# A change to a kernel

A Trainium2 kernel in raw Bass. Each change is traced through the code before it is run; then its result is given, and at the end why.

## The inputs

From the reference program:

~~~python
D_MODEL = 1024
BATCH = 1
SEQ = 256
DEPTH = 2
D_MIX = D_MODEL
DIFF_HEADS = 4
DIFF_QK_DIM = D_MIX // 16
DIFF_V_DIM = 2 * DIFF_QK_DIM
RET_HEADS = 4
RET_K_DIM = D_MIX // 16
RET_V_DIM = D_MIX // 8
D_FF = ((8 * D_MODEL // 3 + 255) // 256) * 256
Q_BLOCK = 128
RET_CHUNK = 128
NORM_EPS = 1e-6
HALF_STEP = 0.5
LAMBDA_INIT_STD = 0.1
DIFF_QK_W = DIFF_HEADS * 2 * DIFF_QK_DIM
DIFF_V_W = DIFF_HEADS * DIFF_V_DIM
RET_QK_W = RET_HEADS * RET_K_DIM
RET_V_W = RET_HEADS * RET_V_DIM
IN_COLS = 2 * DIFF_QK_W + DIFF_V_W + 2 * RET_QK_W + 2 * RET_V_W
OUT_ROWS = DIFF_V_W + RET_V_W
kernel_name = 'hymba_diffattn_retention_macaron'
_drawn_inputs = setup_inputs
def setup_inputs(seed: int = 0) -> dict:
    key = jax.random.key(seed)
    ks = jax.random.split(key, 20)
    f32 = jnp.float32
    def normal(k, shape, scale):
        return jax.random.normal(k, shape, f32) * scale
    def gain(k, shape):
        return 1.0 + 0.02 * jax.random.normal(k, shape, f32)
    return {
        'x': normal(ks[0], (BATCH, SEQ, D_MODEL), 1.0),
        'norm_ffn1': gain(ks[1], (DEPTH, D_MODEL)),
        'w1_gate': normal(ks[2], (DEPTH, D_MODEL, D_FF), D_MODEL ** -0.5),
        'w1_up': normal(ks[3], (DEPTH, D_MODEL, D_FF), D_MODEL ** -0.5),
        'w1_down': normal(ks[4], (DEPTH, D_FF, D_MODEL), D_FF ** -0.5),
        'norm_mix': gain(ks[5], (DEPTH, D_MODEL)),
        'w_in': normal(ks[6], (DEPTH, D_MODEL, IN_COLS), D_MODEL ** -0.5),
        'lambda_q1': normal(ks[7], (DEPTH, DIFF_QK_DIM), LAMBDA_INIT_STD),
        'lambda_k1': normal(ks[8], (DEPTH, DIFF_QK_DIM), LAMBDA_INIT_STD),
        'lambda_q2': normal(ks[9], (DEPTH, DIFF_QK_DIM), LAMBDA_INIT_STD),
        'lambda_k2': normal(ks[10], (DEPTH, DIFF_QK_DIM), LAMBDA_INIT_STD),
        'diff_subln': gain(ks[11], (DEPTH, DIFF_V_DIM)),
        'w_out': normal(ks[12], (DEPTH, OUT_ROWS, D_MODEL), OUT_ROWS ** -0.5),
        'norm_ffn2': gain(ks[13], (DEPTH, D_MODEL)),
        'w2_gate': normal(ks[14], (DEPTH, D_MODEL, D_FF), D_MODEL ** -0.5),
        'w2_up': normal(ks[15], (DEPTH, D_MODEL, D_FF), D_MODEL ** -0.5),
        'w2_down': normal(ks[16], (DEPTH, D_FF, D_MODEL), D_FF ** -0.5),
        'norm_final': gain(ks[17], (D_MODEL,)),
    }
def setup_inputs(seed=0):
    import zlib
    import numpy as np
    out = dict(_drawn_inputs(seed))
    spreads = {}
    factors = {'norm_ffn1': 3.58,
     'lambda_q2': 4.459,
     'diff_subln': 13.26,
     'norm_ffn2': 5.569,
     'norm_final': 8.251}
    for name, (base, spread) in spreads.items():
        noise = np.random.default_rng([zlib.crc32(name.encode()), seed]).standard_normal(out[name].shape)
        drawn = base * np.exp(spread * noise) if base else spread * noise
        out[name] = __import__('jax').numpy.asarray(drawn.astype(out[name].dtype))
    for name, factor in factors.items():
        out[name] = (out[name] * factor).astype(out[name].dtype)
    return out
~~~

## The kernel

This version passes the check below. Parts that the changes do not touch are left out, as marked.

~~~python
from contextlib import ExitStack
import numpy as np
import concourse.bass as bass
from concourse import mybir
F32 = mybir.dt.float32
F32R = mybir.dt.float32r
BF16 = mybir.dt.bfloat16
ALU = mybir.AluOpType
ACT = mybir.ActivationFunctionType
P = 128
D, SEQ, DEPTH = 1024, 256, 2
TT = SEQ // P
KT = D // P
F = ((8 * D // 3 + 255) // 256) * 256
CH = 256
STEPS = F // CH
HEADS = 4
QK = D // 16
V = 2 * QK
EPS = 1e-6
MASKED = -3.0e38
SCALE = QK ** -0.5
PIECE = 2048
RAW, SLOTS = 3, 6
AHEAD = 2
FFN_PIECES = 3 * STEPS
PROJ = 6
MIX_PIECES = 2 * (PROJ - 1) + 4 + 4
MIX0 = FFN_PIECES
FFN2 = MIX0 + MIX_PIECES
LP = FFN2 + FFN_PIECES
assert LP % SLOTS == 0 and STEPS % 2 == 1
LOOPED = (STEPS - 3) // 2
W0 = 2 * (PROJ - 1) + 4
SLOPES = [2.0 ** (-8.0 * (h + 1) / HEADS) for h in range(HEADS)]
LOG_DECAY = [float(np.log(1.0 - 2.0 ** (-5.0 - h))) for h in range(HEADS)]
LAM_INIT = [0.8 - 0.6 * float(np.exp(-0.3 * l)) for l in range(DEPTH)]
def build(nc, x_in, norm_ffn1, w1_gate, w1_up, w1_down, norm_mix, w_in, lam_q1, lam_k1, lam_q2, lam_k2,
          subln, w_out, norm_ffn2, w2_gate, w2_up, w2_down, norm_final, out):
    ctx = ExitStack()
    with ctx:
        def sb(name, shape, dt=F32):
            return ctx.enter_context(nc.sbuf_tensor(name, shape, dt))
        def sem(name):
            return ctx.enter_context(nc.semaphore(name))
# ... lines 46 to 52 left out
        aT_hi = sb("aT_hi", [P, 4, SEQ], F32R)
        aT_lo = sb("aT_lo", [P, 4, SEQ], F32R)
# ... lines 55 to 57 left out
        hidden = hid[:, 512:1024].rearrange("p (t n) -> p t n", t=TT)
# ... lines 59 to 62 left out
        qT = sb("qT", [P, HEADS, SEQ])
        kT = sb("kT", [P, HEADS, SEQ])
        rT = sb("rT", [P, 4, SEQ])
        bias8 = sb("bias8", [P, HEADS, SEQ])
        decay = sb("decay", [P, HEADS, SEQ])
        ident = sb("ident", [P, P])
        lams = qT[:, 0:2, :].rearrange("p a (b n) -> p (a b) n", b=2)
        gsub2 = sb("gsub2", [P, DEPTH, V])
        gsub = sb("gsub", [P, V])
        st = sb("st", [P, 64])
        ssq, rstd, tmp = st[:, 0:2], st[:, 2:4], st[:, 4:8]
        neg_half = st[:, 8:12]
        lam_dot, lam_exp, neg_init, neg_lam = st[:, 12:16], st[:, 16:20], st[:, 20:22], st[:, 22:23]
# ... lines 76 to 80 left out
        def z(h, c, a, b):
            o = ((h % 2) * 2 + c) * 384
            return wide[:, :, :].rearrange("p t n -> p (t n)")[:, o + a:o + b]
        def probsT(h, a, b):
            t = (qT, kT)[h % 2]
            return t[:, 2 * (h // 2):2 * (h // 2) + 2, :].rearrange("p a n -> p (a n)")[:, a:b]
        def retT(h, a, b):
            t = hid[:, :] if h < 2 else rqk[:, :, :].rearrange("p t n -> p (t n)")
            return t[:, (h % 2) * 384 + a:(h % 2) * 384 + b]
        acc = [ctx.enter_context(nc.psum_tensor(f"acc{i}", [P, 512], F32)) for i in range(4)]
        gu = [ctx.enter_context(nc.psum_tensor(f"gu{i}", [P, 512], F32)) for i in range(2)]
        tp = [ctx.enter_context(nc.psum_tensor(f"tp{i}", [P, 512], F32)) for i in range(2)]
# ... lines 93 to 99 left out
        slot_free = sem("slot_free")
        acc_ready, x_new, xg_ready, sq_done, rstd_done, xT_psum, xT_hi_done, xT_lo_done = (
            sem(n) for n in ("acc_ready", "x_new", "xg_ready", "sq_done", "rstd_done", "xT_psum", "xT_hi_done", "xT_lo_done"))
        rstd_tmp, normed = sem("rstd_tmp"), sem("normed")
        gu_ready, silu_done, hidden_done, hT_psum, hT_hi_done, hT_lo_done = (
            sem(n) for n in ("gu_ready", "silu_done", "hidden_done", "hT_psum", "hT_hi_done", "hT_lo_done"))
        proj_ready, proj_read = sem("proj_ready"), sem("proj_read")
        qkT_psum, qkT_done = sem("qkT_psum"), sem("qkT_done")
        scores_ready, max_done, negmax_done, exp_done, rec_steps, probs_part, probs_done = (
            sem(n) for n in ("scores_ready", "max_done", "negmax_done", "exp_done", "rec_steps", "probs_part", "probs_done"))
        probsT_psum, probsT_done, pv_ready, o_sq_done, o_rstd_done, o_done = (
            sem(n) for n in ("probsT_psum", "probsT_done", "pv_ready", "o_sq_done", "o_rstd_done", "o_done"))
        ret_ready, retT_done, ro_ready, ro_sq_done, ro_rstd_done, ro_done = (
# ... lines 113 to 117 left out
        PHASES = 3
        @block.sync
        def _(sp):
            sp.sem_inc(lo_done, RAW)
            sp.dma_start(x[:, 0, :], x_in[0, 0:P, :]).then_inc(x_loaded[0], 16)
            def load(layer, it, pos, srcs, n=PIECE):
                sp.wait_ge(lo_done, LP * layer + SLOTS * it + pos + 1)
                dst = raw[:, pos % RAW, 0:n]
                for half, src in enumerate(srcs):
                    if len(srcs[0].shape) == 3 and srcs[0].shape[1] == 4:
                        d = dst.rearrange("p (k g n) -> p k g n", k=4, g=2)[:, :, half, :]
                    else:
                        d = dst[:, half * n // 2:(half + 1) * n // 2]
                        if len(src.shape) == 3:
                            d = d.rearrange("p (k n) -> p k n", k=src.shape[1])
                    sp.dma_start(d, src).then_inc(raw_loaded[pos % RAW], 16)
            def ffn(layer, base, wg, wu, wd):
                def load_gu(it, pos, j):
                    for h in range(2):
                        rows = [w[layer, h * 512:(h + 1) * 512, bass.ds(j * CH, CH)].rearrange("(k p) n -> p k n", p=P)
                                for w in (wg, wu)]
                        load(layer, it, base + pos + h, rows)
                def load_down(it, pos, j):
                    load(layer, it, base + pos, [wd[layer, bass.ds(j * CH + k * P, P), :] for k in range(2)])
                load_gu(0, 0, 0)
                load_gu(0, 2, 1)
                load_down(0, 4, 0)
                with sp.Fori(0, LOOPED) as it:
                    for u in range(2):
                        load_gu(it, 5 + 3 * u, 2 * it + 2 + u)
                        load_down(it, 7 + 3 * u, 2 * it + 1 + u)
                e = FFN_PIECES - 4
                load_gu(0, e, STEPS - 1)
                load_down(0, e + 2, STEPS - 2)
                load_down(0, e + 3, STEPS - 1)
# ... lines 153 to 172 left out
        def _(pool):
            def load_gain(src):
                pool.dma_start(gain[:, :], src.partition_broadcast(P)).then_inc(gain_loaded, 16)
            def entry(q, tt):
                pool.wait_ge(sq_done, TT * q + tt + 1)
                nc.gpsimd.tensor_scalar(tmp[:, tt:tt + 1], ssq[:, tt:tt + 1], 1.0 / D, EPS, ALU.mult, ALU.add).then_inc(rstd_tmp, 1)
                pool.wait_ge(rstd_tmp, TT * q + tt + 1)
                nc.gpsimd.tensor_tensor(rstd[:, tt:tt + 1], tmp[:, tt:tt + 1], neg_half[:, 0:1], ALU.pow).then_inc(rstd_done, 1)
            def head_factor(layer, i, when, count, done):
                fs = slice(4 * i, 4 * i + 4)
                pool.wait_ge(when, count)
                nc.gpsimd.tensor_scalar(h_tmp[:, fs], h_ssq[:, fs], 1.0 / V, EPS, ALU.mult, ALU.add).then_inc(head_tmp, 1)
                pool.wait_ge(head_tmp, 4 * layer + i + 1)
                nc.gpsimd.tensor_tensor(h_rstd[:, fs], h_tmp[:, fs], neg_half, ALU.pow).then_inc(done, 1)
            nc.gpsimd.memset(ident[:, :], 0.0).then_inc(pool_steps, 1)
            nc.gpsimd.memset(neg_half, -0.5).then_inc(pool_steps, 1)
            pool.wait_ge(pool_steps, 2)
            nc.gpsimd.affine_select(out=ident[:, :], in_=ident[:, :], compare_op=ALU.not_equal, fill=1.0, base=0,
                                    pattern=[[-1, P]], channel_multiplier=1).then_inc(consts_made, 1)
            nc.gpsimd.iota(decay[:, :, :], pattern=[[0, HEADS], [1, SEQ]], base=0, channel_multiplier=-1,
                           allow_small_or_imprecise_dtypes=True).then_inc(pool_steps, 1)
            for i, lam in enumerate((lam_q1, lam_k1, lam_q2, lam_k2)):
                pool.dma_start(lams[:, i, :], lam.rearrange("l n -> (l n)").partition_broadcast(P)).then_inc(lam_loaded, 16)
            pool.dma_start(gsub2[:, :, :].rearrange("p l n -> p (l n)"),
                           subln.rearrange("l n -> (l n)").partition_broadcast(P)).then_inc(lam_loaded, 16)
            for l in range(DEPTH):
                nc.gpsimd.memset(neg_init[:, l:l + 1], -LAM_INIT[l]).then_inc(pool_steps, 1)
            for tt in range(TT):
                entry(0, tt)
            nc.gpsimd.iota(bias8[:, :, :], pattern=[[0, HEADS], [-1, SEQ]], base=P, channel_multiplier=1,
                           allow_small_or_imprecise_dtypes=True).then_inc(pool_steps, 1)
            pool.wait_ge(pool_steps, 4 + DEPTH)
            for h in range(HEADS):
                nc.gpsimd.tensor_scalar(bias8[:, h, :], bias8[:, h, :], -SLOPES[h] / SCALE, None, ALU.mult).then_inc(pool_steps, 1)
            pool.wait_ge(decay_exp, HEADS)
            nc.gpsimd.tensor_scalar(decay[:, :, :], decay[:, :, :], SCALE, None, ALU.mult).then_inc(pool_steps, 1)
            pool.wait_ge(pool_steps, 5 + HEADS + DEPTH)
            nc.gpsimd.affine_select(out=bias8[:, :, :], in_=bias8[:, :, :], compare_op=ALU.is_ge, fill=MASKED, base=P,
                                    pattern=[[0, HEADS], [-1, SEQ]], channel_multiplier=1).then_inc(consts_made, 1)
            nc.gpsimd.affine_select(out=decay[:, :, :], in_=decay[:, :, :], compare_op=ALU.is_ge, fill=0.0, base=0,
                                    pattern=[[0, HEADS], [1, SEQ]], channel_multiplier=-1).then_inc(consts_made, 1)
            def next_gain(q, src):
                pool.wait_ge(xg_ready, 4 * q + 4)
                load_gain(src)
            def mixer_and_ffn2_entry(layer):
                for tt in range(TT):
                    entry(3 * layer + 1, tt)
                next_gain(3 * layer + 1, norm_ffn2[layer, :])
                for pair in range(2):
                    head_factor(layer, pair, o_sq_done, 2 * layer + pair + 1, o_rstd_done)
                for tt in range(TT):
                    head_factor(layer, 2 + tt, ro_sq_done, 2 * layer + tt + 1, ro_rstd_done)
                for tt in range(TT):
                    entry(3 * layer + 2, tt)
            next_gain(0, norm_mix[0, :])
            mixer_and_ffn2_entry(0)
            if DEPTH > 1:
                with pool.Fori(1, DEPTH) as layer:
                    next_gain(3 * layer - 1, norm_ffn1[layer, :])
                    for tt in range(TT):
                        entry(3 * layer, tt)
                    next_gain(3 * layer, norm_mix[layer, :])
                    mixer_and_ffn2_entry(layer)
            next_gain(3 * DEPTH - 1, norm_final[:])
            for tt in range(TT):
                entry(3 * DEPTH, tt)
        @block.scalar
        def _(act):
            def split_hi(layer, pos, it=0, n=PIECE):
                act.wait_ge(raw_loaded[pos % RAW], 32 * (LP // RAW * layer + 2 * it + pos // RAW + 1))
                act.wait_ge(slot_free, LP * layer + SLOTS * it + pos + 1)
                nc.scalar.activation(w_hi[:, pos % SLOTS, 0:n], raw[:, pos % RAW, 0:n], ACT.Copy).then_inc(hi_done, 1)
            def ahead(layer, pos, some=range(AHEAD)):
                for p_ in some:
                    split_hi(layer, pos + p_)
            def ahead_after(layer, f, some):
                if f == 0:
                    ahead(layer, MIX0, some)
                else:
                    with act.If(layer < DEPTH - 1):
                        ahead(layer, LP, some)
            def squares(q, tt):
                if isinstance(q, int) and q == 0:
                    act.wait_ge(x_loaded[tt], 16)
                else:
                    act.wait_ge(x_new, 4 * (q - 1) + 2 * tt + 2)
                nc.scalar.activation(junk.bitcast(BF16)[:, tt * D:(tt + 1) * D], x[:, tt, :], ACT.Square, accum_out=ssq[:, tt:tt + 1]).then_inc(sq_done, 1)
            def xT_parts(q, tt):
                for half in range(2):
                    act.wait_ge(xT_psum, 4 * q + 2 * tt + half + 1)
                    nc.scalar.activation(xT_hi[:, 4 * half:4 * half + 4, tt * P:(tt + 1) * P],
                                         tp[half][:, :].rearrange("p (k n) -> p k n", k=4), ACT.Copy).then_inc(xT_hi_done, 1)
            def enter(q):
                for tt in range(TT):
                    xT_parts(q, tt)
                    squares(q, tt)
            def ffn(layer, f, base):
                s0 = STEPS * (2 * layer + f)
                def silu(s_, tt, it, pos):
                    if tt == 0:
                        act.wait_ge(gu_ready, s_ + 1)
                    else:
                        act.wait_ge(slot_free, SLOTS + LP * layer + SLOTS * it + base + pos + 1)
                    nc.scalar.activation(silu_g[:, tt, :], gu[tt][:, 0:CH], ACT.Silu, scale=rstd[:, tt:tt + 1]).then_inc(silu_done, 1)
                def hidden_hi(e, par, tt):
                    act.wait_ge(hT_psum, e + 1)
                    nc.scalar.activation(aT_hi[:, 2 * par:2 * par + 2, tt * P:(tt + 1) * P],
                                         tp[tt][:, 0:CH].rearrange("p (k n) -> p k n", k=2), ACT.Copy).then_inc(hT_hi_done, 1)
                def step(s_, par, it, pos, nxt):
                    silu(s_, 0, it, pos)
                    nxt(0)
                    silu(s_, 1, it, pos)
                    hidden_hi(2 * s_, par, 0)
                    nxt(1)
                    hidden_hi(2 * s_ + 1, par, 1)
                    nxt(2)
                def pieces(it, *lots):
                    return lambda i: None if lots[i] is None else split_hi(layer, base + lots[i], it)
                def last_lots(i):
                    if i == 0:
                        split_hi(layer, base + FFN_PIECES - 1)
                        ahead_after(layer, f, [0])
                    elif i == 1:
                        ahead_after(layer, f, [1])
                split_hi(layer, base + 2)
                act.wait_ge(rstd_done, TT * (3 * layer + 2 * f) + TT)
                step(s0, 0, 0, 1, pieces(0, 3, 4, None))
                step(s0 + 1, 1, 0, 3, pieces(0, 5, 6, 7))
                with act.Fori(0, LOOPED) as it:
                    for u in range(2):
                        p_ = 8 + 3 * u
                        step(s0 + 2 * it + 2 + u, u, it, 6 + 3 * u, pieces(it, p_, p_ + 1, p_ + 2))
                step(s0 + STEPS - 1, 0, 0, FFN_PIECES - 3, last_lots)
            def head_squares(n, src, done):
                dst, half = h_ssq[:, 4 * n:4 * n + 4], n % 2
                for i in range(4):
                    ins = nc.scalar.activation(junk[:, (4 * half + i) * P:(4 * half + i + 1) * P], src[:, i * P:(i + 1) * P], ACT.Square, accum_out=dst[:, i:i + 1])
                ins.then_inc(done, 1)
            def mixer(layer):
                def read_proj(c, tt, dst, func=ACT.Copy):
                    if tt == 0:
                        act.wait_ge(proj_ready, PROJ * layer + c + 1)
                    else:
                        act.wait_ge(slot_free, SLOTS + LP * layer + MIX0 + (2 * c + 2 if c < PROJ - 1 else W0))
                    nc.scalar.activation(dst, gu[tt][:, :], func, scale=rstd[:, tt:tt + 1]).then_inc(proj_read, 1)
                def exps(h):
                    act.wait_ge(negmax_done, HEADS * layer + h + 1)
                    for t, (a, b) in enumerate(((0, 256), (256, 384))):
                        for c in range(2):
                            i = (h % 2) * 4 + 2 * t + c
                            ins = nc.scalar.activation(z(h, c, a, b), z(h, c, a, b), ACT.Exp, bias=nmx[:, i:i + 1],
                                                       accum_out=sums[:, i:i + 1])
                    ins.then_inc(exp_done, 1)
                def read_probsT(h):
                    act.wait_ge(probsT_psum, HEADS * layer + h + 1)
                    nc.scalar.activation(probsT(h, 0, 384), tp[h % 2][:, 0:384], ACT.Copy).then_inc(probsT_done, 1)
                def mixed_hi(n, dst, src):
                    act.wait_ge(mT_psum, 4 * layer + n + 1)
                    nc.scalar.activation(dst, src[:, :].rearrange("p (k n) -> p k n", k=4), ACT.Copy).then_inc(mT_hi_done, 1)
                def prep(pos, n=PIECE):
                    split_hi(layer, MIX0 + pos, 0, n)
                act.wait_ge(rstd_done, TT * (3 * layer + 1) + TT)
                prep(2)
                for c, dst in enumerate((dq_dk[:, :, 0:512], dq_dk[:, :, 512:1024], dv[:, :, :])):
                    for tt in range(TT):
                        prep(2 * c + 3 + tt)
                        read_proj(c, tt, dst[:, tt, :])
                act.wait_ge(lam_steps, 2 * DEPTH)
                own = bass.ds(2 * layer, 2)
                nc.scalar.activation(lam_exp[:, own], lam_dot[:, own], ACT.Exp).then_inc(lam_exped, 1)
# ... lines 343 to 352 left out
                prep(13, PIECE // 2)
                act.wait_ge(pv_ready, 2 * layer + 1)
                head_squares(0, gu[1], o_sq_done)
                read_probsT(2)
                read_probsT(3)
                prep(14)
                read_proj(5, 0, gate[:, 0, :], ACT.Silu)
                act.wait_ge(pv_ready, 2 * layer + 2)
                head_squares(1, acc[0], o_sq_done)
                for tt in range(TT):
                    act.wait_ge(o_rstd_done, 2 * layer + tt + 1)
                    act.wait_ge(ro_ready, 2 * layer + tt + 1)
                    head_squares(2 + tt, tp[tt], ro_sq_done)
# ... lines 366 to 396 left out
        def _(dve):
            def split_lo(layer, pos, it=0, n=PIECE):
                dve.wait_ge(hi_done, LP * layer + SLOTS * it + pos + 1)
                nc.vector.tensor_tensor(w_lo[:, pos % SLOTS, 0:n], raw[:, pos % RAW, 0:n],
                                        w_hi[:, pos % SLOTS, 0:n].bitcast(F32), ALU.subtract).then_inc(lo_done, 1)
            def ahead(layer, pos, some=range(AHEAD)):
                for p_ in some:
                    split_lo(layer, pos + p_)
            def ahead_after(layer, f, some):
                if f == 0:
                    ahead(layer, MIX0, some)
                else:
                    with dve.If(layer < DEPTH - 1):
                        ahead(layer, LP, some)
            def lo_of(dst, src, hi, done):
                nc.vector.tensor_tensor(dst, src, hi.bitcast(F32), ALU.subtract).then_inc(done, 1)
            def residual(q, tt, factor, used):
                if factor is None:
                    dve.wait_ge(x_loaded[tt], 16)
                    dve.wait_ge(gain0_loaded, 16)
                else:
                    dve.wait_ge(gain_loaded, 16 * q)
                for half in range(2):
                    cols = slice(half * 512, (half + 1) * 512)
                    if factor is not None:
                        if (tt, half) != (1, 1):
                            dve.wait_ge(acc_ready, 3 * (q - 1) + 2 * tt + half + 1)
                        else:
                            dve.wait_ge(slot_free, SLOTS + used)
                        nc.vector.scalar_tensor_tensor(x[:, tt, cols], acc[2 * tt + half][:, :], factor, x[:, tt, cols],
                                                       ALU.mult, ALU.add).then_inc(x_new, 1)
                        dve.wait_ge(x_new, 4 * (q - 1) + 2 * tt + half + 1)
                    nc.vector.tensor_tensor(wide[:, tt, cols], x[:, tt, cols], gain[:, cols], ALU.mult).then_inc(xg_ready, 1)
            def xT_parts(q, tt):
                for half in range(2):
                    dve.wait_ge(xT_hi_done, 4 * q + 2 * tt + half + 1)
                    ks = slice(4 * half, 4 * half + 4)
                    lo_of(xT_lo[:, ks, tt * P:(tt + 1) * P], tp[half][:, :].rearrange("p (k n) -> p k n", k=4),
                          xT_hi[:, ks, tt * P:(tt + 1) * P], xT_lo_done)
            def enter(q, factor, used):
                for tt in range(TT):
                    residual(q, tt, factor, used)
                    xT_parts(q, tt)
            def ffn(layer, f, base):
                e0 = 2 * STEPS * (2 * layer + f)
                def hide(e, tt):
                    dve.wait_ge(silu_done, e + 1)
                    nc.vector.scalar_tensor_tensor(hidden[:, tt, :], gu[tt][:, CH:2 * CH], rstd[:, tt:tt + 1], silu_g[:, tt, :],
                                                   ALU.mult, ALU.mult).then_inc(hidden_done, 1)
                def hidden_lo(e, par, tt):
                    dve.wait_ge(hT_hi_done, e + 1)
                    ks = slice(2 * par, 2 * par + 2)
                    lo_of(aT_lo[:, ks, tt * P:(tt + 1) * P], tp[tt][:, 0:CH].rearrange("p (k n) -> p k n", k=2),
                          aT_hi[:, ks, tt * P:(tt + 1) * P], hT_lo_done)
                def step(e, par, it, nxt):
                    hide(e, 0)
                    nxt(0)
                    hide(e + 1, 1)
                    hidden_lo(e, par, 0)
                    nxt(1)
                    hidden_lo(e + 1, par, 1)
                    nxt(2)
                def pieces(it, *lots):
                    return lambda i: None if lots[i] is None else split_lo(layer, base + lots[i], it)
                def last_lots(i):
                    if i == 0:
                        split_lo(layer, base + FFN_PIECES - 1)
                        ahead_after(layer, f, [0])
                    elif i == 1:
                        ahead_after(layer, f, [1])
                split_lo(layer, base + 2)
                step(e0, 0, 0, pieces(0, 3, 4, None))
                step(e0 + 2, 1, 0, pieces(0, 5, 6, 7))
                with dve.Fori(0, LOOPED) as it:
                    for u in range(2):
                        p_ = 8 + 3 * u
                        step(e0 + 4 * it + 4 + 2 * u, u, it, pieces(it, p_, p_ + 1, p_ + 2))
                step(e0 + 2 * (STEPS - 1), 0, 0, last_lots)
            def mixer(layer):
                def prep(pos, n=PIECE):
                    split_lo(layer, MIX0 + pos, 0, n)
                def read_qkT(n, dst):
                    dve.wait_ge(qkT_psum, 6 * layer + n + 1)
                    nc.vector.tensor_copy(dst, tp[n % 2][:, :].rearrange("p (k n) -> p k n", k=4)).then_inc(qkT_done, 1)
                def biased_max(h):
# ... lines 482 to 492 left out
                    dve.wait_ge(max_done, 4 * (HEADS * layer + h + 1))
                    nc.vector.tensor_scalar(nmx[:, hs], mx[:, hs], -1.0, None, ALU.mult).then_inc(negmax_done, 1)
                def probs(h):
                    hs = slice((h % 2) * 4, (h % 2) * 4 + 4)
# ... lines 497 to 500 left out
                    odd = rec[:, (h % 2) * 4 + 1:(h % 2) * 4 + 4:2]
                    nc.vector.tensor_scalar(odd, odd, neg_lam, None, ALU.mult).then_inc(rec_steps, 1)
                    for t, (a, b) in enumerate(((0, 256), (256, 384))):
                        i = (h % 2) * 4 + 2 * t
                        nc.vector.tensor_scalar(z(h, 0, a, b), z(h, 0, a, b), rec[:, i:i + 1], None, ALU.mult).then_inc(probs_part, 1)
                    dve.wait_ge(rec_steps, 2 * g + 2)
                    for t, (a, b) in enumerate(((0, 256), (256, 384))):
                        i = (h % 2) * 4 + 2 * t + 1
                        dve.wait_ge(probs_part, 2 * g + t + 1)
                        nc.vector.scalar_tensor_tensor(z(h, 0, a, b), z(h, 1, a, b), rec[:, i:i + 1], z(h, 0, a, b),
                                                       ALU.mult, ALU.add).then_inc(probs_done, 1)
                def diff_norm(pair, src):
                    dve.wait_ge(o_rstd_done, 2 * layer + pair + 1)
                    for t in range(TT):
                        for hh in range(2):
                            i = 2 * t + hh
                            ins = nc.vector.scalar_tensor_tensor(
                                dv[:, t, (2 * pair + hh) * V:(2 * pair + hh + 1) * V], src[:, i * V:(i + 1) * V],
                                h_rstd[:, 4 * pair + i:4 * pair + i + 1], gsub[:, :], ALU.mult, ALU.mult)
                    ins.then_inc(o_done, 1)
                def mixed_lo(n, dst, hi, src):
                    dve.wait_ge(mT_hi_done, 4 * layer + n + 1)
                    lo_of(dst, src[:, :].rearrange("p (k n) -> p k n", k=4), hi, mT_lo_done)
# ... lines 524 to 600 left out
            for tt in range(TT):
                dve.wait_ge(rstd_done, TT * q + tt + 1)
                dve.wait_ge(xg_ready, 4 * q + 2 * tt + 2)
                for half in range(2):
                    cols = slice(half * 512, (half + 1) * 512)
                    nc.vector.tensor_scalar(x[:, tt, cols], wide[:, tt, cols], rstd[:, tt:tt + 1], None, ALU.mult).then_inc(normed, 1)
        @block.tensor
        def _(pe):
            def three(out_, s_hi, s_lo, m_hi, m_lo, first, last):
                nc.tensor.matmul(out_, s_hi, m_hi, start=first, stop=False)
                nc.tensor.matmul(out_, s_hi, m_lo, start=False, stop=False)
                return nc.tensor.matmul(out_, s_lo, m_hi, start=False, stop=last)
            def piece_ready(layer, pos, it=0):
                pe.wait_ge(lo_done, LP * layer + SLOTS * it + pos + 1 + RAW)
            def enter_T(q, tt):
                for half in range(2):
                    pe.wait_ge(xg_ready, 4 * q + 2 * tt + half + 1)
                    if tt:
                        pe.wait_ge(xT_lo_done, 4 * q + half + 1)
                    for k in range(4):
                        c = (4 * half + k) * P
                        ins = nc.tensor.transpose(tp[half][:, k * P:(k + 1) * P], wide[:, tt, c:c + P], ident[:, :])
                    ins.then_inc(xT_psum, 1)
            def project(layer, it, tt, pos, n_pieces, ready, hook=None, entry=None):
                kk = KT // n_pieces
                for h in range(n_pieces):
                    slot = (pos + h) % SLOTS
                    if tt == 0:
                        piece_ready(layer, pos + h, it)
                    for k in range(kk):
                        kt = h * kk + k
                        if entry is not None and kt in (0, KT // 2):
                            pe.wait_ge(xT_lo_done, 4 * entry + 2 * tt + (kt > 0) + 1)
                        if hook and kt == KT // 2:
                            hook()
                        cs, ts = slice(k * 512, (k + 1) * 512), slice(tt * P, (tt + 1) * P)
                        ins = three(gu[tt][:, :], xT_hi[:, kt, ts], xT_lo[:, kt, ts], w_hi[:, slot, cs], w_lo[:, slot, cs],
                                    kt == 0, kt == KT - 1)
                    if tt == 1:
                        ins.then_inc(slot_free, 1)
                if tt == 0:
                    ins.then_inc(ready, 1)
            def add_rows(layer, it, tt, pos, src_hi, src_lo, k0, first=False, last=False):
                if tt == 0:
                    piece_ready(layer, pos, it)
                slot = pos % SLOTS
                for half in range(2):
                    for k in range(2):
                        cs, ts = slice(k * D + half * 512, k * D + (half + 1) * 512), slice(tt * P, (tt + 1) * P)
                        ins = three(acc[2 * tt + half][:, :], src_hi[:, k0 + k, ts], src_lo[:, k0 + k, ts],
                                    w_hi[:, slot, cs], w_lo[:, slot, cs], first and k == 0, last and k == 1)
                    if (tt, half) == (1, 1):
                        ins.then_inc(slot_free, 1)
                    elif last:
                        ins.then_inc(acc_ready, 1)
            def ffn(layer, f, base):
                e0 = 2 * STEPS * (2 * layer + f)
                q = 3 * layer + 2 * f
                def up(e, it, pos, tt, hook=None, guard=True, entry=None):
                    if guard:
                        pe.wait_ge(hidden_done, e - 1)
                    project(layer, it, tt, base + pos, 2, gu_ready, hook, entry)
                def hidden_T(e, tt, guard=True):
                    pe.wait_ge(hidden_done, e + 1)
                    if guard:
                        pe.wait_ge(hT_lo_done, e - 1)
                    for k in range(2):
                        ins = nc.tensor.transpose(tp[tt][:, k * P:(k + 1) * P], hidden[:, tt, k * P:(k + 1) * P], ident[:, :])
                    ins.then_inc(hT_psum, 1)
                def down(e, it, pos, par, tt, **kw):
                    pe.wait_ge(hT_lo_done, e + 1)
                    add_rows(layer, it, tt, base + pos, aT_hi, aT_lo, 2 * par, **kw)
                up(e0, 0, 0, 0, lambda: enter_T(q, 1), guard=False, entry=q)
                up(e0 + 1, 0, 0, 1, guard=False, entry=q)
                hidden_T(e0, 0, guard=False)
                up(e0 + 2, 0, 2, 0, lambda: hidden_T(e0 + 1, 1, guard=False))
                up(e0 + 3, 0, 2, 1)
                for tt in range(TT):
                    hidden_T(e0 + 2 + tt, tt)
                    down(e0 + tt, 0, 4, 0, tt, first=True)
                with pe.Fori(0, LOOPED) as it:
                    for u in range(2):
                        e = e0 + 4 * it + 4 + 2 * u
                        for tt in range(TT):
                            up(e + tt, it, 5 + 3 * u, tt)
                        for tt in range(TT):
                            hidden_T(e + tt, tt)
                            down(e - 2 + tt, it, 7 + 3 * u, 1 - u, tt)
                e, p_ = e0 + 2 * (STEPS - 1), FFN_PIECES - 4
                for tt in range(TT):
                    up(e + tt, 0, p_, tt)
                for tt in range(TT):
                    if tt == 0:
                        hidden_T(e, 0)
                    down(e - 2 + tt, 0, p_ + 2, 1, tt)
                    if tt == 0:
                        hidden_T(e + 1, 1)
                    if tt:
                        enter_T(q + 1, 0)
                    down(e + tt, 0, p_ + 3, 0, tt, last=True)
            def mixer(layer):
                q = 3 * layer + 1
                n_read = 2 * PROJ * layer
                def block_of(c, tt, hook=None):
                    if c:
                        pe.wait_ge(proj_read, n_read + 2 * c - 1 + tt)
                    project(layer, 0, tt, MIX0 + 2 * c, 2 if c < PROJ - 1 else 4, proj_ready, hook, None if c else q)
                def transposes(dst, srcs, done):
                    for i, src in enumerate(srcs):
                        ins = nc.tensor.transpose(dst[:, i * P:(i + 1) * P], src, ident[:, :])
                    ins.then_inc(done, 1)
                def four(src):
                    return [src[:, i * P:(i + 1) * P] for i in range(4)]
                def scores(h):
                    for a, b, qt in ((0, SEQ, 1), (SEQ, 384, 0)):
                        for c in range(2):
                            rows = slice(c * QK, (c + 1) * QK)
                            ins = nc.tensor.matmul(acc[2 * (h % 2) + c][:, a:b], qT[rows, h, qt * P:(qt + 1) * P],
                                                   kT[rows, h, 0:b - a], start=True, stop=True)
                    ins.then_inc(scores_ready, 1)
                def transpose_probs(h):
                    pe.wait_ge(probs_done, 2 * (HEADS * layer + h) + 2)
                    transposes(tp[h % 2], [z(h, 0, i * P, (i + 1) * P) for i in range(3)], probsT_psum)
                def causal(dst, done):
                    for cols, pairs in dst:
                        for i, (blk, vt) in enumerate(pairs):
                            ins = nc.tensor.matmul(cols, blk, vt, start=i == 0, stop=i == len(pairs) - 1)
                    ins.then_inc(done, 1)
# ... lines 729 to 738 left out
                def qk_T(c, tt):
                    pe.wait_ge(proj_read, n_read + 2 * c - 1 + tt)
                    if c == 2:
                        pe.wait_ge(qkT_done, 6 * layer + tt + 1)
                    transposes(tp[tt], four(dq_dk[:, tt, (c - 1) * 512:c * 512]), qkT_psum)
# ... lines 744 to 788 left out
                def diff_T():
                    pe.wait_ge(o_done, 2 * layer + 2)
                    for tt in range(TT):
                        transposes(acc[2 + tt], four(dv[:, tt, :]), mT_psum)
# ... lines 793 to 812 left out
_INS = ['x', 'norm_ffn1', 'w1_gate', 'w1_up', 'w1_down', 'norm_mix', 'w_in', 'lambda_q1', 'lambda_k1', 'lambda_q2',
        'lambda_k2', 'diff_subln', 'w_out', 'norm_ffn2', 'w2_gate', 'w2_up', 'w2_down', 'norm_final']
def kernel(**inputs):
# ... lines 816 to 821 left out
    for name in _INS:
        a = _np.ascontiguousarray(inputs[name])
        arrays[f"in_{name}_dram"] = a
        args.append(nc.dram_tensor(f"in_{name}_dram", a.shape, _mybir.dt.from_np(a.dtype), kind="ExternalInput").ap())
    out = nc.dram_tensor("out_0_dram", (1, 256, 1024), _mybir.dt.float32, kind="ExternalOutput").ap()
# ... lines 827 to 830 left out
~~~

## The check

Each version is built for the chip and then run in the instruction-level simulator with its race detector on. The run must end, and the outputs must be finite and agree with the reference within bounds. A version can fail by a data race, a semaphore race, a deadlock, NaN or inf, wrong values, a read of memory that it has not written, or a refusal by the build. The simulator fills memory that was never written with NaN and refuses most reads of bytes that still belong to an earlier tile. The race detector takes semaphore waits and drains, with what follows from them, as order. Queue order serves between TensorE's matmuls and transposes, except in the row-tile case below; on another engine it does not order a compute instruction's write after an earlier compute instruction's read, whatever the distance. It also counts as data races, when nothing orders them, two engines on one PSUM bank and 32-partition quadrant, reads included; two matmuls from different row tiles of one tiling mode into one bank and quadrant; and two Pool instructions in which different Q7 cores both read or both write the same 16 partitions, the cores being counted from each operand's start partition. A wait on an engine's compute instruction covers its earlier compute instructions. Most reads of SBUF or PSUM bytes last written under another tensor's name are refused, padding included.

## Change 1, to the kernel above

~~~diff
--- before.py
+++ after.py
@@ -5,6 +5,7 @@
 F32 = mybir.dt.float32
 F32R = mybir.dt.float32r
 BF16 = mybir.dt.bfloat16
+U16 = mybir.dt.uint16
 ALU = mybir.AluOpType
 ACT = mybir.ActivationFunctionType
 P = 128
@@ -66,6 +67,9 @@
         bias8 = sb("bias8", [P, HEADS, SEQ])
         decay = sb("decay", [P, HEADS, SEQ])
         ident = sb("ident", [P, P])
+        halves = kT[:, 0:2, :].rearrange("p a n -> p (a n)").bitcast(U16).rearrange("p (t h n) -> p t h n", t=TT, h=2)
+        halvesT = kT[:, 2:4, :].rearrange("p a n -> p (a n)").bitcast(U16).rearrange("p (t h n) -> p t h n", t=TT, h=2)
+        hidT = qT[:, 2:4, :]
         lams = qT[:, 0:2, :].rearrange("p a (b n) -> p (a b) n", b=2)
         gsub2 = sb("gsub2", [P, DEPTH, V])
         gsub = sb("gsub", [P, V])
@@ -103,6 +107,9 @@
         rstd_tmp, normed = sem("rstd_tmp"), sem("normed")
         gu_ready, silu_done, hidden_done, hT_psum, hT_hi_done, hT_lo_done = (
             sem(n) for n in ("gu_ready", "silu_done", "hidden_done", "hT_psum", "hT_hi_done", "hT_lo_done"))
+        pool_seen, halves_seen = sem("pool_seen"), sem("halves_seen")
+        halvesT_loaded = [sem(f"halvesT_loaded{i}") for i in range(TT)]
+        halves_done, hidT_done, dT_hi_done, dT_lo_done = (sem(n) for n in ("halves_done", "hidT_done", "dT_hi_done", "dT_lo_done"))
         proj_ready, proj_read = sem("proj_ready"), sem("proj_read")
         qkT_psum, qkT_done = sem("qkT_psum"), sem("qkT_done")
         scores_ready, max_done, negmax_done, exp_done, rec_steps, probs_part, probs_done = (
@@ -184,6 +191,32 @@
                 nc.gpsimd.tensor_scalar(h_tmp[:, fs], h_ssq[:, fs], 1.0 / V, EPS, ALU.mult, ALU.add).then_inc(head_tmp, 1)
                 pool.wait_ge(head_tmp, 4 * layer + i + 1)
                 nc.gpsimd.tensor_tensor(h_rstd[:, fs], h_tmp[:, fs], neg_half, ALU.pow).then_inc(done, 1)
+            def next_gain(q, src):
+                pool.wait_ge(xg_ready, 4 * q + 4)
+                load_gain(src)
+            def turn_out(d, e, tt):
+                pool.wait_ge(hidden_done, e + 1)
+                pool.sem_inc(pool_seen, 1)
+                nc.gpsimd.tensor_copy(halves[:, tt, :, :], hidden[:, tt, :].bitcast(U16).rearrange("p (n h) -> p h n", h=2)).then_inc(halves_done, 1)
+            def turn_back(d, tt):
+                pool.wait_ge(halvesT_loaded[tt], 8 * (d - tt) + 16)
+                pool.sem_inc(pool_seen, 1)
+                nc.gpsimd.tensor_copy(hidT[:, tt, :].bitcast(U16).rearrange("p (n h) -> p h n", h=2), halvesT[:, tt, :, :]).then_inc(hidT_done, 1)
+            def step(d, e, again=True):
+                for tt in range(TT):
+                    turn_out(d + tt, e + tt, tt)
+                for tt in range(TT):
+                    if again:
+                        pool.wait_ge(dT_lo_done, d + tt - 1)
+                    turn_back(d + tt, tt)
+            def first_steps(layer, f):
+                i = 2 * layer + f
+                step(2 * (STEPS - 1) * i, 2 * STEPS * i, False)
+            def ffn(layer, f):
+                i = 2 * layer + f
+                d0, e0 = 2 * (STEPS - 1) * i, 2 * STEPS * i
+                with pool.Fori(1, STEPS - 1) as s_:
+                    step(2 * s_ + d0, 2 * s_ + e0)
             nc.gpsimd.memset(ident[:, :], 0.0).then_inc(pool_steps, 1)
             nc.gpsimd.memset(neg_half, -0.5).then_inc(pool_steps, 1)
             pool.wait_ge(pool_steps, 2)
@@ -199,6 +232,8 @@
                 nc.gpsimd.memset(neg_init[:, l:l + 1], -LAM_INIT[l]).then_inc(pool_steps, 1)
             for tt in range(TT):
                 entry(0, tt)
+            next_gain(0, norm_mix[0, :])
+            first_steps(0, 0)
             nc.gpsimd.iota(bias8[:, :, :], pattern=[[0, HEADS], [-1, SEQ]], base=P, channel_multiplier=1,
                            allow_small_or_imprecise_dtypes=True).then_inc(pool_steps, 1)
             pool.wait_ge(pool_steps, 4 + DEPTH)
@@ -211,9 +246,6 @@
                                     pattern=[[0, HEADS], [-1, SEQ]], channel_multiplier=1).then_inc(consts_made, 1)
             nc.gpsimd.affine_select(out=decay[:, :, :], in_=decay[:, :, :], compare_op=ALU.is_ge, fill=0.0, base=0,
                                     pattern=[[0, HEADS], [1, SEQ]], channel_multiplier=-1).then_inc(consts_made, 1)
-            def next_gain(q, src):
-                pool.wait_ge(xg_ready, 4 * q + 4)
-                load_gain(src)
             def mixer_and_ffn2_entry(layer):
                 for tt in range(TT):
                     entry(3 * layer + 1, tt)
@@ -224,16 +256,17 @@
                     head_factor(layer, 2 + tt, ro_sq_done, 2 * layer + tt + 1, ro_rstd_done)
                 for tt in range(TT):
                     entry(3 * layer + 2, tt)
-            next_gain(0, norm_mix[0, :])
-            mixer_and_ffn2_entry(0)
-            if DEPTH > 1:
-                with pool.Fori(1, DEPTH) as layer:
-                    next_gain(3 * layer - 1, norm_ffn1[layer, :])
+            for layer in range(DEPTH):
+                if layer:
                     for tt in range(TT):
                         entry(3 * layer, tt)
                     next_gain(3 * layer, norm_mix[layer, :])
-                    mixer_and_ffn2_entry(layer)
-            next_gain(3 * DEPTH - 1, norm_final[:])
+                    first_steps(layer, 0)
+                ffn(layer, 0)
+                mixer_and_ffn2_entry(layer)
+                next_gain(3 * layer + 2, norm_ffn1[layer + 1, :] if layer < DEPTH - 1 else norm_final[:])
+                first_steps(layer, 1)
+                ffn(layer, 1)
             for tt in range(TT):
                 entry(3 * DEPTH, tt)
         @block.scalar
@@ -267,25 +300,44 @@
                     xT_parts(q, tt)
                     squares(q, tt)
             def ffn(layer, f, base):
-                s0 = STEPS * (2 * layer + f)
+                i = 2 * layer + f
+                s0, d0 = STEPS * i, 2 * (STEPS - 1) * i
                 def silu(s_, tt, it, pos):
                     if tt == 0:
                         act.wait_ge(gu_ready, s_ + 1)
                     else:
                         act.wait_ge(slot_free, SLOTS + LP * layer + SLOTS * it + base + pos + 1)
                     nc.scalar.activation(silu_g[:, tt, :], gu[tt][:, 0:CH], ACT.Silu, scale=rstd[:, tt:tt + 1]).then_inc(silu_done, 1)
-                def hidden_hi(e, par, tt):
-                    act.wait_ge(hT_psum, e + 1)
+                def turn(d, tt):
+                    act.wait_ge(halves_done, d + 1)
+                    act.sem_inc(halves_seen, 1)
+                    act.dma_start(halvesT[:, tt, :, :].rearrange("p h (k n) -> p (h k) n", k=2),
+                                  halves[:, tt, :, :].rearrange("p h n -> p (h n)"), transpose=True).then_inc(halvesT_loaded[tt], 16)
+                def turned_hi(d, par, tt):
+                    act.wait_ge(hidT_done, d + 1)
+                    nc.scalar.activation(aT_hi[:, 2 * par:2 * par + 2, tt * P:(tt + 1) * P],
+                                         hidT[:, tt, :].rearrange("p (k n) -> p k n", k=2), ACT.Copy).then_inc(dT_hi_done, 1)
+                def last_hi(par, tt):
+                    act.wait_ge(hT_psum, 2 * i + tt + 1)
                     nc.scalar.activation(aT_hi[:, 2 * par:2 * par + 2, tt * P:(tt + 1) * P],
                                          tp[tt][:, 0:CH].rearrange("p (k n) -> p k n", k=2), ACT.Copy).then_inc(hT_hi_done, 1)
-                def step(s_, par, it, pos, nxt):
+                def step(s_, d, par, it, pos, nxt):
+                    silu(s_, 0, it, pos)
+                    nxt(0)
+                    turn(d, 0)
+                    silu(s_, 1, it, pos)
+                    nxt(1)
+                    turn(d + 1, 1)
+                    turned_hi(d, par, 0)
+                    nxt(2)
+                    turned_hi(d + 1, par, 1)
+                def last_step(s_, par, it, pos, nxt):
                     silu(s_, 0, it, pos)
                     nxt(0)
                     silu(s_, 1, it, pos)
-                    hidden_hi(2 * s_, par, 0)
+                    last_hi(par, 0)
                     nxt(1)
-                    hidden_hi(2 * s_ + 1, par, 1)
-                    nxt(2)
+                    last_hi(par, 1)
                 def pieces(it, *lots):
                     return lambda i: None if lots[i] is None else split_hi(layer, base + lots[i], it)
                 def last_lots(i):
@@ -296,13 +348,13 @@
                         ahead_after(layer, f, [1])
                 split_hi(layer, base + 2)
                 act.wait_ge(rstd_done, TT * (3 * layer + 2 * f) + TT)
-                step(s0, 0, 0, 1, pieces(0, 3, 4, None))
-                step(s0 + 1, 1, 0, 3, pieces(0, 5, 6, 7))
+                step(s0, d0, 0, 0, 1, pieces(0, 3, 4, None))
+                step(s0 + 1, d0 + 2, 1, 0, 3, pieces(0, 5, 6, 7))
                 with act.Fori(0, LOOPED) as it:
                     for u in range(2):
                         p_ = 8 + 3 * u
-                        step(s0 + 2 * it + 2 + u, u, it, 6 + 3 * u, pieces(it, p_, p_ + 1, p_ + 2))
-                step(s0 + STEPS - 1, 0, 0, FFN_PIECES - 3, last_lots)
+                        step(s0 + 2 * it + 2 + u, d0 + 4 * it + 4 + 2 * u, u, it, 6 + 3 * u, pieces(it, p_, p_ + 1, p_ + 2))
+                last_step(s0 + STEPS - 1, 0, 0, FFN_PIECES - 3, last_lots)
             def head_squares(n, src, done):
                 dst, half = h_ssq[:, 4 * n:4 * n + 4], n % 2
                 for i in range(4):
@@ -438,24 +490,39 @@
                     residual(q, tt, factor, used)
                     xT_parts(q, tt)
             def ffn(layer, f, base):
-                e0 = 2 * STEPS * (2 * layer + f)
-                def hide(e, tt):
+                i = 2 * layer + f
+                e0, d0 = 2 * STEPS * i, 2 * (STEPS - 1) * i
+                def hide(e, tt, guard=None):
                     dve.wait_ge(silu_done, e + 1)
+                    if guard is not None:
+                        dve.wait_ge(halves_done, guard)
                     nc.vector.scalar_tensor_tensor(hidden[:, tt, :], gu[tt][:, CH:2 * CH], rstd[:, tt:tt + 1], silu_g[:, tt, :],
                                                    ALU.mult, ALU.mult).then_inc(hidden_done, 1)
-                def hidden_lo(e, par, tt):
-                    dve.wait_ge(hT_hi_done, e + 1)
+                def turned_lo(d, par, tt):
+                    dve.wait_ge(dT_hi_done, d + 1)
+                    ks = slice(2 * par, 2 * par + 2)
+                    lo_of(aT_lo[:, ks, tt * P:(tt + 1) * P], hidT[:, tt, :].rearrange("p (k n) -> p k n", k=2),
+                          aT_hi[:, ks, tt * P:(tt + 1) * P], dT_lo_done)
+                def last_lo(par, tt):
+                    dve.wait_ge(hT_hi_done, 2 * i + tt + 1)
                     ks = slice(2 * par, 2 * par + 2)
                     lo_of(aT_lo[:, ks, tt * P:(tt + 1) * P], tp[tt][:, 0:CH].rearrange("p (k n) -> p k n", k=2),
                           aT_hi[:, ks, tt * P:(tt + 1) * P], hT_lo_done)
-                def step(e, par, it, nxt):
-                    hide(e, 0)
+                def step(e, d, par, it, nxt, guard=True):
+                    hide(e, 0, d - 1 if guard else None)
                     nxt(0)
-                    hide(e + 1, 1)
-                    hidden_lo(e, par, 0)
+                    hide(e + 1, 1, d if guard else None)
                     nxt(1)
-                    hidden_lo(e + 1, par, 1)
+                    turned_lo(d, par, 0)
                     nxt(2)
+                    turned_lo(d + 1, par, 1)
+                def last_step(e, d, par, nxt):
+                    hide(e, 0, d - 1)
+                    nxt(0)
+                    hide(e + 1, 1, d)
+                    last_lo(par, 0)
+                    nxt(1)
+                    last_lo(par, 1)
                 def pieces(it, *lots):
                     return lambda i: None if lots[i] is None else split_lo(layer, base + lots[i], it)
                 def last_lots(i):
@@ -465,13 +532,13 @@
                     elif i == 1:
                         ahead_after(layer, f, [1])
                 split_lo(layer, base + 2)
-                step(e0, 0, 0, pieces(0, 3, 4, None))
-                step(e0 + 2, 1, 0, pieces(0, 5, 6, 7))
+                step(e0, d0, 0, 0, pieces(0, 3, 4, None), False)
+                step(e0 + 2, d0 + 2, 1, 0, pieces(0, 5, 6, 7))
                 with dve.Fori(0, LOOPED) as it:
                     for u in range(2):
                         p_ = 8 + 3 * u
-                        step(e0 + 4 * it + 4 + 2 * u, u, it, pieces(it, p_, p_ + 1, p_ + 2))
-                step(e0 + 2 * (STEPS - 1), 0, 0, last_lots)
+                        step(e0 + 4 * it + 4 + 2 * u, d0 + 4 * it + 4 + 2 * u, u, it, pieces(it, p_, p_ + 1, p_ + 2))
+                last_step(e0 + 2 * (STEPS - 1), d0 + 2 * (STEPS - 1), 0, last_lots)
             def mixer(layer):
                 def prep(pos, n=PIECE):
                     split_lo(layer, MIX0 + pos, 0, n)
@@ -654,50 +721,46 @@
                     elif last:
                         ins.then_inc(acc_ready, 1)
             def ffn(layer, f, base):
-                e0 = 2 * STEPS * (2 * layer + f)
+                i = 2 * layer + f
+                e0, d0 = 2 * STEPS * i, 2 * (STEPS - 1) * i
                 q = 3 * layer + 2 * f
                 def up(e, it, pos, tt, hook=None, guard=True, entry=None):
                     if guard:
                         pe.wait_ge(hidden_done, e - 1)
                     project(layer, it, tt, base + pos, 2, gu_ready, hook, entry)
-                def hidden_T(e, tt, guard=True):
+                def hidden_T(e, tt):
                     pe.wait_ge(hidden_done, e + 1)
-                    if guard:
-                        pe.wait_ge(hT_lo_done, e - 1)
                     for k in range(2):
                         ins = nc.tensor.transpose(tp[tt][:, k * P:(k + 1) * P], hidden[:, tt, k * P:(k + 1) * P], ident[:, :])
                     ins.then_inc(hT_psum, 1)
-                def down(e, it, pos, par, tt, **kw):
-                    pe.wait_ge(hT_lo_done, e + 1)
+                def down(ready, it, pos, par, tt, **kw):
+                    pe.wait_ge(*ready)
                     add_rows(layer, it, tt, base + pos, aT_hi, aT_lo, 2 * par, **kw)
                 up(e0, 0, 0, 0, lambda: enter_T(q, 1), guard=False, entry=q)
                 up(e0 + 1, 0, 0, 1, guard=False, entry=q)
-                hidden_T(e0, 0, guard=False)
-                up(e0 + 2, 0, 2, 0, lambda: hidden_T(e0 + 1, 1, guard=False))
+                up(e0 + 2, 0, 2, 0)
                 up(e0 + 3, 0, 2, 1)
                 for tt in range(TT):
-                    hidden_T(e0 + 2 + tt, tt)
-                    down(e0 + tt, 0, 4, 0, tt, first=True)
+                    down((dT_lo_done, d0 + tt + 1), 0, 4, 0, tt, first=True)
                 with pe.Fori(0, LOOPED) as it:
                     for u in range(2):
-                        e = e0 + 4 * it + 4 + 2 * u
+                        n = 4 * it + 4 + 2 * u
                         for tt in range(TT):
-                            up(e + tt, it, 5 + 3 * u, tt)
+                            up(e0 + n + tt, it, 5 + 3 * u, tt)
                         for tt in range(TT):
-                            hidden_T(e + tt, tt)
-                            down(e - 2 + tt, it, 7 + 3 * u, 1 - u, tt)
+                            down((dT_lo_done, d0 + n - 1 + tt), it, 7 + 3 * u, 1 - u, tt)
                 e, p_ = e0 + 2 * (STEPS - 1), FFN_PIECES - 4
                 for tt in range(TT):
                     up(e + tt, 0, p_, tt)
                 for tt in range(TT):
                     if tt == 0:
                         hidden_T(e, 0)
-                    down(e - 2 + tt, 0, p_ + 2, 1, tt)
+                    down((dT_lo_done, d0 + 2 * (STEPS - 1) - 1 + tt), 0, p_ + 2, 1, tt)
                     if tt == 0:
                         hidden_T(e + 1, 1)
                     if tt:
                         enter_T(q + 1, 0)
-                    down(e + tt, 0, p_ + 3, 0, tt, last=True)
+                    down((hT_lo_done, 2 * i + tt + 1), 0, p_ + 3, 0, tt, last=True)
             def mixer(layer):
                 q = 3 * layer + 1
                 n_read = 2 * PROJ * layer
~~~

### Trace

1. Inventory, in the diff's order.
 - Names: `U16`; `halves` (`kT[:, 0:2]`), `halvesT` (`kT[:, 2:4]`), `hidT` (`qT[:, 2:4]`); eight semaphores.
 - Pool: `next_gain` moves up; `turn_out`, `turn_back`, `step`, `first_steps` and `ffn` are new; first steps precede the `bias8` work; the layer loop is unrolled.
 - ACT: `turn` issues a transposing DMA, `turned_hi` reads `hidT`, `last_step` keeps the `tp` path.
 - DVE: `hide` gains a `halves_done` guard; `turned_lo`, `last_lo`.
 - PE: `hidden_T` remains only in the last step; `down` waits `dT_lo_done` or `hT_lo_done`.

2. Shapes and values. `kT[:, 0:2, :]` holds 512 fp32 per partition, which is 1024 u16 = 2 x 2 x 256. `turn_out` writes `halves[p, tt, h, n]`, half h of `hidden[p, tt, n]`. The DMA input is [128, 512] and the output [128, 4, 128], with block j = 2h + k. So `halvesT[p, tt, h, 128k+n]` = `halves[n, tt, h, 128k+p]`. `turn_back` rejoins both halves into `hidT[p, tt, 128k+n]` = `hidden[n, tt, 128k+p]`, the layout that `tp[tt]` had. A u16 value is below 2^24, so an fp32-internal Pool copy keeps it exact.

3. Legality. The Trainium skill's "DMA: Bandwidth & Descriptors" asks for a transpose on SP or ACT, an SBUF destination, 2-byte data, a partition count that is a multiple of 16, and 32-byte alignment. ACT issues it; 128 partitions; tile offsets are multiples of 1024 bytes. The only transposing stream in the printed lines is ACT's, so the warning about two streams is not met. Pool touches SBUF only, and all its operands start at partition 0, so the cores keep to their own partitions.

4. Counts. F = 2816, `STEPS` = 11, `LOOPED` = 4. Ten steps per FFN are turned: `first_steps` does step 0 and `Fori(1, 10)` does 1 to 9, so d advances by 20 = `2 * (STEPS - 1)`. `halvesT_loaded[tt]` for d = 0 wants 16, for d = 2 wants 32, for d = 18 wants 160; i = 1 starts at 20 and wants 176. One DMA per step and tt gives exactly these. Is there ever a second DMA on one semaphore in flight? `turn(d + 2)` follows `turned_hi(d)`, whose `act.wait_ge(hidT_done, d + 1)` needs the earlier load complete.

5. Overwrites of the staging buffers.
 - `hidden`: at d = 2, tt = 0 the guard is `halves_done` ≥ 1, covering copy 0; tt = 1 waits 2, covering copy 1. In the last step, d0+19 and d0+20 cover copies 18 and 19. The unguarded first step of a later FFN follows `gu_ready`, which covers PE's final `hidden_T`.
 - `halves`: Pool rewrites it after its own wait for the preceding load in `turn_back`.
 - `halvesT`: ordered by the `hidT_done` wait of step 4.
 - `hidT`: `pool.wait_ge(dT_lo_done, d + tt - 1)` is 1 at d = 2, tt = 0, covering `turned_lo(0)` and through it `turned_hi(0)`. With `again=False` after FFN2 of layer 0, Pool's chain starts at a new `hidden_done` from DVE, which covers DVE's earlier `turned_lo`.

6. Does losing the PE transpose expose `aT_hi`? `turned_hi` of step s overwrites the parity read by the down of s-2. Its chain reaches `gu_ready` of step s. PE issues up(2) after down(0), up(3) after down(1), and up(10) after down(8). A wait on PE's instruction covers those readers. `aT_lo` comes later still, after `dT_hi_done`.

7. PE waits. The first down waits d0+1 and d0+2. In the loop, n = 4 waits d0+3 and d0+4, which is step 1, parity 1; n = 18 waits d0+17 and d0+18, step 8, parity 0. The closing pair waits d0+19 and d0+20, step 9. The final down waits `hT_lo_done` 2i+1 and 2i+2, matching `last_lo`. All agree.

8. PSUM `tp`. The removed guard protected `tp` from successive `hidden_T` calls. Only one per bank per FFN remains. Before it, `up(e0 + 1, ..., entry=q)` waited for all four `xT_lo_done`. `enter_T(q + 1, 0)` afterwards writes `tp[1]`, last read by `last_lo(1)`; its `xg_ready` wait is on a later DVE instruction. Closed by `pe.wait_ge(xg_ready, 4 * q + 2 * tt + half + 1)`.

9. Deadlock around one step. ACT: silu 0, split 5, `turn(2)`, silu 1, split 6, `turn(3)`, `turned_hi(2)`, split 7, `turned_hi(3)`. `turn(2)` needs Pool's copy, which needs hide 0, which needs silu 0. Split 5 needs raw piece 2 released, done before step 0. Split 6 needs lo 3 and slot piece 0; split 7 needs lo 4 and piece 1, consumed before silu 1 passes. DVE places hide 1 and lo 6 before `turned_lo`. In step 2, split 10 needs piece 4, consumed by down(0), which precedes up(2). Both engines keep piece order 2, 3, 4, ..., so `lo_done` keeps its meaning. No cycle here.

10. Pool's setup now lies between step 0 and step 1. `pool.wait_ge(decay_exp, HEADS)` stands before `ffn(0, 0)`, and ACT's step 1 needs that loop. If ACT made the decay exponentials only after its first FFN, or if it waited for the `bias8` iota at the start, this would hang. Those ACT lines are left out. The decay iota and the memsets still come ahead of `first_steps`, so an exponential at ACT's start has its input. This remains an unseen dependency and not a finding.

11. Gain loads. q = 0 loads `norm_mix[0]`, q = 1 `norm_ffn2[0]`, q = 2 `norm_ffn1[1]`, and q = 5 `norm_final`; each waits `xg_ready` 4q+4. The order and the count of 16 per q are unchanged. Pool's `entry` of the next phase comes after its FFN loop, and ACT's closing step asks nothing of Pool.

12. Mixer reuse of `qT` and `kT`. `read_qkT` runs on DVE after `turned_lo`, whose `dT_hi_done` chain covers Pool, ACT and DMA uses; DVE's own read of `hidT` is covered through PE's `dT_lo_done` wait and then `qkT_psum`. In the other direction, FFN2's staging follows `gu_ready`, after PE's reads of `probsT`. `lams` occupies `qT[:, 0:2]`, disjoint from `hidT`. The views keep the tensors' own names, so no foreign-name read arises.

13. Weighing. No printed line gives a fault. The riskiest new access is Pool's overwrite of `hidT` while ACT and DVE may read it, closed by `pool.wait_ge(dT_lo_done, d + tt - 1)`. The residual risks are the place of ACT's decay exponentials (a hang) and the builder's acceptance of the 3-D transpose destination. The forecast is that the version passes.

Verdict before the run: it passes the check (chance of passing: 80 in 100).

### Result

The version passed the check. It also gave the right result on a Trainium2 chip.

## Why change 1 passed

A near version failed with a semaphore race:

~~~text
SemaphoreRace: Pool (I-671) waits for semaphore $136 halvesT_loaded >= 16, which can be met by Activation (I-1051) (incremented it to 16) and also by Activation (I-1065) (incremented it to 32): on hardware the wait may pass after either.
~~~

From that version to this one:

~~~diff
--- before.py
+++ after.py
@@ -109,6 +109,6 @@
             sem(n) for n in ("gu_ready", "silu_done", "hidden_done", "hT_psum", "hT_hi_done", "hT_lo_done"))
         pool_seen, halves_seen = sem("pool_seen"), sem("halves_seen")
-        halves_done, halvesT_loaded, hidT_done, dT_hi_done, dT_lo_done = (
-            sem(n) for n in ("halves_done", "halvesT_loaded", "hidT_done", "dT_hi_done", "dT_lo_done"))
+        halvesT_loaded = [sem(f"halvesT_loaded{i}") for i in range(TT)]
+        halves_done, hidT_done, dT_hi_done, dT_lo_done = (sem(n) for n in ("halves_done", "hidT_done", "dT_hi_done", "dT_lo_done"))
         proj_ready, proj_read = sem("proj_ready"), sem("proj_read")
         qkT_psum, qkT_done = sem("qkT_psum"), sem("qkT_done")
@@ -200,5 +200,5 @@
                 nc.gpsimd.tensor_copy(halves[:, tt, :, :], hidden[:, tt, :].bitcast(U16).rearrange("p (n h) -> p h n", h=2)).then_inc(halves_done, 1)
             def turn_back(d, tt):
-                pool.wait_ge(halvesT_loaded, 16 * d + 16)
+                pool.wait_ge(halvesT_loaded[tt], 8 * (d - tt) + 16)
                 pool.sem_inc(pool_seen, 1)
                 nc.gpsimd.tensor_copy(hidT[:, tt, :].bitcast(U16).rearrange("p (n h) -> p h n", h=2), halvesT[:, tt, :, :]).then_inc(hidT_done, 1)
@@ -313,5 +313,5 @@
                     act.sem_inc(halves_seen, 1)
                     act.dma_start(halvesT[:, tt, :, :].rearrange("p h (k n) -> p (h k) n", k=2),
-                                  halves[:, tt, :, :].rearrange("p h n -> p (h n)"), transpose=True).then_inc(halvesT_loaded, 16)
+                                  halves[:, tt, :, :].rearrange("p h n -> p (h n)"), transpose=True).then_inc(halvesT_loaded[tt], 16)
                 def turned_hi(d, par, tt):
                     act.wait_ge(hidT_done, d + 1)
~~~

The version holds because each in-flight transpose has its own semaphore. In an ACT `step`, `turn(d, 0)` and `turn(d + 1, 1)` are both issued before `turned_hi(d, par, 0)`, so two DMAs can be in flight together. The near version had both raise one `halvesT_loaded`, with Pool waiting for `16 * d + 16`. The message shows the result: the wait `>= 16` "can be met by Activation (I-1051)" and also by I-1065. These are likely the tt = 0 and tt = 1 transposes of the first step.

The DMA page of the Trainium skill gives the chip side. DMA completion is not FIFO per issuing engine, and two DMAs in flight on one semaphore can fill each other's count. Pool could then copy `halvesT[:, 0]` before it has landed.

Here `halvesT_loaded` is a list indexed by tt, and the wait is `8 * (d - tt) + 16`. That gives 16, 32, ..., 160 for each tt in the first FFN, and 176 at d = 20. The next DMA on the same semaphore, `turn(d + 2, tt)`, comes after `act.wait_ge(hidT_done, d + 1)` in `turned_hi`. That count needs Pool's `turn_back(d)`, which has already waited for the full load. So only one DMA per semaphore is in flight, and each wait has one increment that can meet it.

The ambiguity rule comes from the message, and the completion rule from the skill.

The trace in hindsight. Step 4 decided it: it asked whether a second DMA could be in flight on one semaphore and closed that with `act.wait_ge(hidT_done, d + 1)`. Its counts of 16, 32, 160 and 176 recompute correctly. Step 5 closed the reuse of `hidden`, `halves` and `hidT`.

Step 10 rested on left-out ACT lines around `decay_exp`. The pass shows that the wait before `ffn(0, 0)` does not hang. It also settles the doubt in step 13 about the builder accepting the 3-D transpose destination, and the separate chip run gave the right result. The slot count in step 9 leans on the initial value of `slot_free`, which is not printed.

To carry over. When a change puts two DMAs in flight before the first is awaited, check that each has its own semaphore or that the first wait on a shared one counts both, and that the next DMA on that semaphore is ordered after the full-count wait or after the increments which that wait counts.
